# A change to a kernel

A Trainium2 kernel in Tile. Each change is traced through the code before it is run; then its result is given, and at the end why.

## The inputs

From the reference program:

~~~python
D_MODEL = 1024
BATCH = 1
SEQ = 1024
DEPTH = 2
MIX_WIDTH = D_MODEL
MLA_WIDTH = D_MODEL // 2
SGU_WIDTH = D_MODEL // 4
POOL_WIDTH = D_MODEL // 4
MLA_HEADS = 4
V_HEAD = MLA_WIDTH // MLA_HEADS
QK_NOPE = 64
QK_ROPE = 32
QK_HEAD = QK_NOPE + QK_ROPE
Q_LORA = D_MODEL // 4
KV_LORA = D_MODEL // 8
ROPE_THETA = 10000.0
Q_BLOCK = 128
SGU_HEADS = 4
SGU_HEAD_DIM = SGU_WIDTH // SGU_HEADS
CHUNK = 128
POOL_WINDOWS = (2, 4, 8, 16)
POOL_GROUPS = len(POOL_WINDOWS)
POOL_GROUP_DIM = POOL_WIDTH // POOL_GROUPS
IN_WIDTH = Q_LORA + KV_LORA + QK_ROPE + 2 * SGU_WIDTH + POOL_WIDTH
FFN_HIDDEN = -(-8 * D_MODEL // (3 * 256)) * 256
EPS = 1e-6
kernel_name = "hybrid_mla_sgu_pool_block"
_drawn_inputs = setup_inputs
def setup_inputs(seed: int = 0) -> dict:
    key = jax.random.key(seed)
    ks = jax.random.split(key, 24)
    f32 = jnp.float32
    def dense(k, shape, fan_in):
        return jax.random.normal(k, shape, f32) * fan_in ** -0.5
    def gain(k, shape):
        return 1.0 + 0.01 * jax.random.normal(k, shape, f32)
    x = jax.random.normal(ks[0], (BATCH, SEQ, D_MODEL), f32)
    start = jax.random.randint(ks[1], (BATCH, 1), 0, 4096, dtype=jnp.int32)
    positions = start + jnp.arange(SEQ, dtype=jnp.int32)[None, :]
    return {
        "x": x,
        "positions": positions,
        "g_mix_norm": gain(ks[2], (DEPTH, D_MODEL)),
        "w_in": dense(ks[3], (DEPTH, D_MODEL, IN_WIDTH), D_MODEL),
        "g_q_lat": gain(ks[4], (DEPTH, Q_LORA)),
        "w_q_up": dense(ks[5], (DEPTH, Q_LORA, MLA_HEADS * QK_HEAD), Q_LORA),
        "g_kv_lat": gain(ks[6], (DEPTH, KV_LORA)),
        "w_kv_up": dense(ks[7], (DEPTH, KV_LORA, MLA_HEADS * (QK_NOPE + V_HEAD)), KV_LORA),
        "g_q_head": gain(ks[8], (DEPTH, QK_HEAD)),
        "g_k_head": gain(ks[9], (DEPTH, QK_HEAD)),
        "g_sgu_v": gain(ks[10], (DEPTH, SGU_WIDTH)),
        "w_spatial": dense(ks[11], (DEPTH, SGU_HEADS, CHUNK, CHUNK), CHUNK),
        "b_spatial": 1.0 + 0.01 * jax.random.normal(ks[12], (DEPTH, SGU_HEADS, CHUNK), f32),
        "w_pool": dense(ks[13], (DEPTH, POOL_GROUPS, POOL_GROUP_DIM, POOL_GROUP_DIM), POOL_GROUP_DIM),
        "pool_scale": 1.0 + 0.1 * jax.random.normal(ks[14], (DEPTH, POOL_WIDTH), f32),
        "g_out_mla": gain(ks[15], (DEPTH, MLA_WIDTH)),
        "g_out_sgu": gain(ks[16], (DEPTH, SGU_WIDTH)),
        "g_out_pool": gain(ks[17], (DEPTH, POOL_WIDTH)),
        "w_out": dense(ks[18], (DEPTH, MIX_WIDTH, D_MODEL), MIX_WIDTH),
        "g_ffn_norm": gain(ks[19], (DEPTH, D_MODEL)),
        "w_gate": dense(ks[20], (DEPTH, D_MODEL, FFN_HIDDEN), D_MODEL),
        "w_up": dense(ks[21], (DEPTH, D_MODEL, FFN_HIDDEN), D_MODEL),
        "w_down": dense(ks[22], (DEPTH, FFN_HIDDEN, D_MODEL), FFN_HIDDEN),
    }
def setup_inputs(seed=0):
    import zlib
    import numpy as np
    out = dict(_drawn_inputs(seed))
    spreads = {}
    factors = {'g_mix_norm': 4.443,
     'g_q_lat': 8.0,
     'g_kv_lat': 5.007,
     'g_q_head': 8.0,
     'g_k_head': 8.0,
     'g_sgu_v': 52.609,
     'b_spatial': 40.169,
     'g_out_mla': 22.897,
     'g_out_sgu': 30.277,
     'g_out_pool': 31.849,
     'g_ffn_norm': 7.823}
    for name, (base, spread) in spreads.items():
        noise = np.random.default_rng([zlib.crc32(name.encode()), seed]).standard_normal(out[name].shape)
        drawn = base * np.exp(spread * noise) if base else spread * noise
        out[name] = __import__('jax').numpy.asarray(drawn.astype(out[name].dtype))
    for name, factor in factors.items():
        out[name] = (out[name] * factor).astype(out[name].dtype)
    return out
~~~

## The kernel

This version passes the check below.

~~~python
import math
from contextlib import ExitStack
import numpy as np
import concourse.bass as bass
import concourse.tile as tile
from concourse import mybir
from concourse._compat import with_exitstack
F32 = mybir.dt.float32
F32R = mybir.dt.float32r
I32 = mybir.dt.int32
AF = mybir.ActivationFunctionType
ALU = mybir.AluOpType
AX = mybir.AxisListType
PSUM = bass.MemoryType.PSUM
P = 128
L = 2
T = 1024
D = 1024
NK = D // P
TH = 512
NH = 4
QK = 96
NOPE = 64
ROPE = 32
VH = 128
FT = 22
GROUPS = [2, 4, 4, 4, 4, 4]
EPS = 1e-6
SCALE = 1.0 / math.sqrt(QK)
NEG = -3.0e38
C_MIX, C_FFN, C_OUT, C_LAT, C_Q, C_K, C_B, C_PS = 0, 8, 16, 24, 27, 28, 29, 33
NCOL = 35
def _pieces(n):
    from fractions import Fraction
    pi = Fraction(314159265358979323846264338327950288419716939937510582097494459230781640628620899, 10 ** 80)
    v = 1 / (2 * pi)
    out = []
    for _ in range(n):
        e = math.floor(math.log2(float(v)))
        q = Fraction(2) ** (e - 11)
        c = (v // q) * q
        out.append(float(c))
        v -= c
    return out
TURN = _pieces(5)
INV_FREQ = (1.0 / (np.float32(10000.0) ** (np.arange(16, dtype=np.float32) / np.float32(16)))).astype(np.float32)
MAGIC = 1.5 * 2.0 ** 23
@with_exitstack
def trunk_kernel(ctx, tc, xin, pos, cols, w1, w2, w3, wq, wkv, gsgu, grope, wsp, wpl, wo, wg, wu, wd2, wd4,
                 ident_in, keep_in, caus_in, invf_in, cnt_in, out):
    nc = tc.nc
    V, S, G, PE = nc.vector, nc.scalar, nc.gpsimd, nc.tensor
    def pool(name, bufs, **kw):
        return ctx.enter_context(tc.tile_pool(name=name, bufs=bufs, **kw))
    cst = pool("cst", 1)
    sb = pool("sb", 1)
    mmp = pool("mmp", 4, space=PSUM)
    sp = pool("sp", 2, space=PSUM)
    tp = pool("tp", 1, space=PSUM)
    op = pool("op", 1, space=PSUM)
    cnt = [0]
    def nm(s):
        cnt[0] += 1
        return f"{s}{cnt[0]}"
    def sbt(tag, shape, bufs, dt=F32):
        return sb.tile([P] + list(shape), dt, tag=tag, bufs=bufs, name=nm(tag))
    def big(shape=(2, 512), dt=F32):
        return sbt("xin", shape, 16, dt)
    def kvact(shape=(2, 512), dt=F32):
        return sbt("kv", shape, 10, dt)
    def two():
        return sbt("two", (512,), 3)
    def tmp3(shape):
        return sbt("tmp3", shape, 2)
    def small(n=8):
        return sbt("sm", (8,), 24)[:, :n]
    def mm():
        return mmp.tile([P, 512], F32, tag="mm", name=nm("mm"))
    def tb():
        return tp.tile([P, 512], F32, tag="t", name=nm("t"))
    def const(shape, src, name, dt=F32):
        t = cst.tile([P] + list(shape), dt, tag=name, name=name)
        nc.sync.dma_start(t, src)
        return t
    xt = {}
    for hf in range(2):
        for k in range(NK):
            xt[hf, k] = cst.tile([P, TH], F32, tag=f"x{hf}_{k}", name=f"x{hf}_{k}")
    col = []
    for l in range(L):
        col.append(const((NCOL,), cols[l], f"col{l}"))
    for k in range(NK):
        nc.sync.dma_start(xt[0, k], xin[k, 0])
        if k == 0:
            pass
    ident = const((P,), ident_in, "ident")
    for k in range(NK):
        nc.scalar.dma_start(xt[1, k], xin[k, 1])
    caus = const((P,), caus_in, "caus")
    keep = const((P,), keep_in, "keep")
    cntt = const((2, 16), cnt_in, "cntt")
    invf = const((16,), invf_in, "invf")
    post = const((8,), pos, "post", I32)
    half = cst.tile([P, 8], F32, tag="half", name="half")
    V.memset(half, -0.5)
    cosT = cst.tile([P, 8, 16], F32, tag="cosT", name="cosT")
    sinT = cst.tile([P, 8, 16], F32, tag="sinT", name="sinT")
    halo = cst.tile([P, 2, 16], F32, tag="halo", name="halo")
    def rsqrt(t, n):
        G.tensor_tensor(t, t, half[:, :n], op=ALU.pow)
    def split_w(dram, n):
        raw = sbt("wraw", (512,), 3)
        nc.sync.dma_start(raw[:, :n], dram)
        hl = sbt("whl", (2, 512), 4, F32R)
        S.copy(hl[:, 0, :n], raw[:, :n])
        V.tensor_tensor(hl[:, 1, :n], raw[:, :n], hl[:, 0, :n].bitcast(F32), op=ALU.subtract)
        return hl
    def split_scaled(hl, src, g):
        S.activation(hl[:, 0, :], src, AF.Copy, scale=g)
        V.scalar_tensor_tensor(hl[:, 1, :], src, g, hl[:, 0, :].bitcast(F32), op0=ALU.mult, op1=ALU.subtract)
    def mm3(ps, a, b, asl, bsl, first, last):
        PE.matmul(ps, lhsT=a[:, 0, asl], rhs=b[:, 0, bsl], start=first, stop=False)
        PE.matmul(ps, lhsT=a[:, 0, asl], rhs=b[:, 1, bsl], start=False, stop=False)
        PE.matmul(ps, lhsT=a[:, 1, asl], rhs=b[:, 0, bsl], start=False, stop=last)
    def sumsq(acc, src, first):
        if first:
            S.activation(acc, src, AF.Square)
        else:
            q = two()
            S.activation(q, src, AF.Square)
            V.tensor_add(acc, acc, q)
    def col_stats(acc, n):
        t = tb()
        for j in range(4):
            PE.transpose(t[:, j * P:(j + 1) * P], acc[:, j * P:(j + 1) * P], ident)
        r = small(4)
        V.reduce_sum(r, t.rearrange("p (j f) -> p j f", j=4), axis=AX.X)
        V.tensor_scalar(r, r, 1.0 / n, EPS, op0=ALU.mult, op1=ALU.add)
        rsqrt(r, 4)
        return r
    def row_bcast(r):
        t = tb()
        for j in range(4):
            PE.transpose(t[:, j * P:(j + 1) * P], r[:, j:j + 1].to_broadcast([P, P]), ident)
        o = sbt("rrow", (512,), 2)
        S.copy(o, t)
        return o
    def rope_tables():
        ang = two()[:, :128].rearrange("p (a b) -> p a b", a=8)
        pf = small(8)
        V.tensor_copy(pf, post)
        V.tensor_tensor(ang, pf.unsqueeze(2).to_broadcast([P, 8, 16]),
                        invf.unsqueeze(1).to_broadcast([P, 8, 16]), op=ALU.mult)
        ang = ang.rearrange("p a b -> p (a b)")
        ah = sbt("two", (512,), 3, F32R)
        V.tensor_copy(ah[:, :128], ang)
        ahf = ah[:, :128].bitcast(F32)
        V.tensor_tensor(ang, ang, ahf, op=ALU.subtract)
        pr = big((8, 128))
        rd = big((8, 128))
        tot = two()[:, :128]
        parts = [(ahf, c) for c in TURN[:4]] + [(ang, c) for c in TURN[:4]]
        for j, (a, c) in enumerate(parts):
            V.tensor_scalar(pr[:, j, :], a, c, None, op0=ALU.mult)
        def frac(p, r):
            V.tensor_scalar(r, p, MAGIC, None, op0=ALU.add)
            V.tensor_scalar(r, r, MAGIC, None, op0=ALU.subtract)
            V.tensor_tensor(p, p, r, op=ALU.subtract)
        frac(pr, rd)
        frac(pr, rd)
        V.reduce_sum(tot, pr.rearrange("p j f -> p f j"), axis=AX.X)
        for a, c in ((ahf, TURN[4]), (ang, TURN[4])):
            V.scalar_tensor_tensor(tot, a, c, tot, op0=ALU.mult, op1=ALU.add)
        r = rd[:, 0, :]
        frac(tot, r)
        S.activation(sinT.rearrange("p a b -> p (a b)"), tot, AF.Sin, scale=6.283185)
        V.tensor_scalar(tot, tot, 0.25, None, op0=ALU.add)
        frac(tot, r)
        S.activation(cosT.rearrange("p a b -> p (a b)"), tot, AF.Sin, scale=6.283185)
    def layer_consts(l):
        w = {}
        w["wq"] = const((2, 384), wq[l], "wq")
        w["wkv"] = const((768,), wkv[l], "wkv")
        w["gsgu"] = const((256,), gsgu[l], "gsgu")
        w["grope"] = const((2, 32), grope[l], "grope")
        w["wpl"] = const((2, 128), wpl[l], "wpl")
        w["wsp"] = const((4, 128), wsp[l], "wsp")
        V.tensor_tensor(w["wsp"], w["wsp"], keep.unsqueeze(1).to_broadcast([P, 4, P]), op=ALU.mult)
        return w
    def gcol(l, base, k, n=P):
        return col[l][:n, base + k:base + k + 1]
    def zin(l, hf, k):
        hl = sbt("zi", (2, 512), 2, F32R)
        split_scaled(hl, xt[hf, k], gcol(l, C_MIX, k))
        return hl
    def z1(l, hf):
        acc = sbt("acc", (512,), 3)
        ps = []
        for k in range(NK):
            sumsq(acc, xt[hf, k], k == 0)
            a = zin(l, hf, k)
            w = split_w(w1[l, k], 416)
            for t in range(4):
                if k == 0:
                    ps.append(mm())
                mm3(ps[t][:, :416], a, w, slice(t * P, (t + 1) * P), slice(0, 416), k == 0, k == NK - 1)
        r = col_stats(acc, D)
        lats = []
        ss = small(8)
        for t in range(4):
            lat = sbt("lat", (416,), 4)
            S.copy(lat, ps[t][:, :416])
            q = two()
            S.activation(q[:, :256], lat[:, :256], AF.Square, accum_out=ss[:, t:t + 1])
            S.activation(q[:, 256:384], lat[:, 256:384], AF.Square, accum_out=ss[:, 4 + t:5 + t])
            lats.append(lat)
        c = small(8)
        r2 = small(4)
        V.tensor_tensor(r2, r, r, op=ALU.mult)
        V.scalar_tensor_tensor(c[:, 0:4], ss[:, 0:4], 1.0 / 256, r2, op0=ALU.mult, op1=ALU.mult)
        V.scalar_tensor_tensor(c[:, 4:8], ss[:, 4:8], 1.0 / 128, r2, op0=ALU.mult, op1=ALU.mult)
        V.tensor_scalar(c, c, EPS, None, op0=ALU.add)
        rsqrt(c, 8)
        V.tensor_tensor(c[:, 0:4], c[:, 0:4], r, op=ALU.mult)
        V.tensor_tensor(c[:, 4:8], c[:, 4:8], r, op=ALU.mult)
        return lats, r, c
    def mla_proj(l, hf, w, lats, r, c, kts, vts, qts):
        for t in range(4):
            lat = lats[t]
            qk = big((8, 96))
            V.tensor_scalar(qk[:, 4:8, 64:96], lat[:, 384:416].unsqueeze(1).to_broadcast([P, 4, 32]),
                            r[:, t:t + 1], None, op0=ALU.mult)
            S.activation(lat[:, 0:256], lat[:, 0:256], AF.Copy, scale=c[:, t:t + 1])
            S.activation(lat[:, 256:384], lat[:, 256:384], AF.Copy, scale=c[:, 4 + t:5 + t])
            tps = tb()
            for j in range(3):
                PE.transpose(tps[:, j * P:(j + 1) * P], lat[:, j * P:(j + 1) * P], ident)
            lt = tmp3((3, 128))
            V.tensor_tensor(lt, tps[:, :384].rearrange("p (a b) -> p a b", a=3),
                            col[l][:, C_LAT:C_LAT + 3].unsqueeze(2).to_broadcast([P, 3, P]), op=ALU.mult)
            pq = mm()
            PE.matmul(pq[:, :384], lhsT=lt[:, 0, :], rhs=w["wq"][:, 0, :], start=True, stop=False)
            PE.matmul(pq[:, :384], lhsT=lt[:, 1, :], rhs=w["wq"][:, 1, :], start=False, stop=True)
            S.copy(qk[:, 0:4, :].rearrange("p a b -> p (a b)"), pq[:, :384])
            pk = mm()
            PE.matmul(pk[:, :256], lhsT=lt[:, 2, :], rhs=w["wkv"][:, 0:256], start=True, stop=True)
            V.tensor_copy(qk[:, 4:8, 0:64], pk[:, :256].rearrange("p (a b) -> p a b", a=4))
            pv = mm()
            PE.matmul(pv, lhsT=lt[:, 2, :], rhs=w["wkv"][:, 256:768], start=True, stop=True)
            pair = hf * 2 + t // 2
            if t % 2 == 0:
                vts[pair] = kvact()
                kts[pair] = kvact((4, 256))
                qts[pair] = kvact((4, 256)) if hf == 0 else big((4, 256))
            S.copy(vts[pair][:, t % 2, :], pv)
            sq = tmp3((8, 96))
            S.activation(sq, qk, AF.Square)
            rs = small(8)
            V.reduce_sum(rs, sq, axis=AX.X)
            V.tensor_scalar(rs, rs, 1.0 / QK, EPS, op0=ALU.mult, op1=ALU.add)
            rsqrt(rs, 8)
            V.tensor_tensor(qk, qk, rs.unsqueeze(2).to_broadcast([P, 8, QK]), op=ALU.mult)
            xr = qk[:, :, 64:96]
            V.tensor_tensor(qk[:, 0:4, 64:96], qk[:, 0:4, 64:96],
                            w["grope"][:, 0:1, :].to_broadcast([P, 4, 32]), op=ALU.mult)
            V.tensor_tensor(qk[:, 4:8, 64:96], qk[:, 4:8, 64:96],
                            w["grope"][:, 1:2, :].to_broadcast([P, 4, 32]), op=ALU.mult)
            tt = hf * 4 + t
            rt = tmp3((3, 8, 32))
            cb = cosT[:, tt:tt + 1, :].to_broadcast([P, 8, 16])
            sb_ = sinT[:, tt:tt + 1, :].to_broadcast([P, 8, 16])
            V.tensor_tensor(rt[:, 0, :, 0:16], xr[:, :, 0:16], cb, op=ALU.mult)
            V.tensor_tensor(rt[:, 0, :, 16:32], xr[:, :, 16:32], cb, op=ALU.mult)
            V.tensor_tensor(rt[:, 1, :, 0:16], xr[:, :, 16:32], sb_, op=ALU.mult)
            V.tensor_tensor(rt[:, 1, :, 16:32], xr[:, :, 0:16], sb_, op=ALU.mult)
            V.tensor_tensor(xr[:, :, 0:16], rt[:, 0, :, 0:16], rt[:, 1, :, 0:16], op=ALU.subtract)
            V.tensor_tensor(xr[:, :, 16:32], rt[:, 0, :, 16:32], rt[:, 1, :, 16:32], op=ALU.add)
            for j, (dst, cc) in enumerate(((qts[pair], C_Q), (kts[pair], C_K))):
                tq = tb()
                for h in range(4):
                    PE.transpose(tq[:QK, h * P:(h + 1) * P], qk[:, 4 * j + h, :], ident)
                S.activation(dst[:QK, :, (t % 2) * P:(t % 2 + 1) * P],
                             tq[:QK].rearrange("p (a b) -> p a b", a=4), AF.Copy, scale=gcol(l, cc, 0, QK))
    def z2(l, hf):
        ps = []
        for k in range(NK):
            a = zin(l, hf, k)
            w = split_w(w2[l, k], 512)
            for t in range(4):
                if k == 0:
                    ps.append(mm())
                mm3(ps[t], a, w, slice(t * P, (t + 1) * P), slice(0, 512), k == 0, k == NK - 1)
        uvs = []
        for pr in range(2):
            uv = big((2, 512))
            for j in range(2):
                S.copy(uv[:, j, :], ps[2 * pr + j])
            uvs.append(uv)
        return uvs
    def sgu(l, hf, w, uvs, r, mix):
        ss = small(4)
        for t in range(4):
            q = two()
            S.activation(q[:, :256], uvs[t // 2][:, t % 2, 256:512], AF.Square, accum_out=ss[:, t:t + 1])
        c = small(4)
        V.tensor_tensor(c, r, r, op=ALU.mult)
        V.scalar_tensor_tensor(c, ss, 1.0 / 256, c, op0=ALU.mult, op1=ALU.mult)
        V.tensor_scalar(c, c, EPS, None, op0=ALU.add)
        rsqrt(c, 4)
        V.tensor_tensor(c, c, r, op=ALU.mult)
        sg = small(4)
        for pr in range(2):
            uv = uvs[pr]
            for j in range(2):
                t = 2 * pr + j
                V.scalar_tensor_tensor(uv[:, j, 256:512], uv[:, j, 256:512], c[:, t:t + 1], w["gsgu"],
                                       op0=ALU.mult, op1=ALU.mult)
            pz = mm()
            for h in range(4):
                PE.matmul(pz[:, h * P:(h + 1) * P], lhsT=w["wsp"][:, h, :],
                          rhs=uv[:, :, 256 + h * 64:256 + (h + 1) * 64], start=True, stop=True)
            zc = two()
            V.tensor_tensor(zc.rearrange("p (h x) -> p h x", h=4), pz.rearrange("p (h x) -> p h x", h=4),
                            col[l][:, C_B:C_B + 4].unsqueeze(2).to_broadcast([P, 4, P]), op=ALU.add)
            zv = zc.rearrange("p (h c x) -> p h c x", h=4, c=2)
            for j in range(2):
                t = 2 * pr + j
                u = uv[:, j, 0:256].rearrange("p (h x) -> p h x", h=4)
                V.scalar_tensor_tensor(u, zv[:, :, j, :], r[:, t:t + 1], u, op0=ALU.mult, op1=ALU.mult)
                S.activation(uv[:, j, 256:512], uv[:, j, 0:256], AF.Square, accum_out=sg[:, t:t + 1])
        V.tensor_scalar(sg, sg, 1.0 / 256, EPS, op0=ALU.mult, op1=ALU.add)
        rsqrt(sg, 4)
        for t in range(4):
            u = uvs[t // 2][:, t % 2, 0:256]
            V.tensor_scalar(u, u, sg[:, t:t + 1], None, op0=ALU.mult)
        for f in range(2):
            tps = tb()
            for t in range(4):
                PE.transpose(tps[:, t * P:(t + 1) * P], uvs[t // 2][:, t % 2, f * P:(f + 1) * P], ident)
            mix[4 + f] = big((2, 512), F32R)
            split_scaled(mix[4 + f], tps, gcol(l, C_OUT, 4 + f))
    def z3(l, hf, r):
        ps = [mm(), mm()]
        for k in range(NK):
            a = zin(l, hf, k)
            w = split_w(w3[l, k], 256)
            for f in range(2):
                mm3(ps[f], w, a, slice(f * P, (f + 1) * P), slice(0, 512), k == 0, k == NK - 1)
        rr = row_bcast(r)
        pins = []
        for f in range(2):
            pin = sbt("pin", (528,), 2)
            if hf == 0:
                V.memset(pin[:, 0:16], 0.0)
            else:
                V.tensor_copy(pin[:, 0:16], halo[:, f, :])
            V.tensor_tensor(pin[:, 16:528], ps[f], rr, op=ALU.mult)
            if hf == 0:
                V.tensor_copy(halo[:, f, :], pin[:, 512:528])
            pins.append(pin)
        return pins
    def pool_mix(l, hf, w, pins, mix):
        acc = sbt("acc", (512,), 3)
        for f in range(2):
            pin = pins[f]
            sums = tmp3((528,))
            more = tmp3((528,))
            V.tensor_add(sums[:, 1:528], pin[:, 1:528], pin[:, 0:527])
            if f == 0:
                V.tensor_add(more[64:128, 3:528], sums[64:128, 3:528], sums[64:128, 1:526])
            else:
                V.tensor_add(more[:, 3:528], sums[:, 3:528], sums[:, 1:526])
                V.tensor_add(sums[:, 7:528], more[:, 7:528], more[:, 3:524])
                V.tensor_add(more[64:128, 15:528], sums[64:128, 15:528], sums[64:128, 7:520])
            wins = ((2, 4), (8, 16))[f]
            o = 16
            if hf == 0:
                for src, lo in ((sums, 0), (more, 64)):
                    s16 = src[lo:lo + 64, 16:32]
                    V.tensor_tensor(s16, s16, cntt[lo:lo + 64, f, :], op=ALU.mult)
                    V.tensor_tensor(pin[lo:lo + 64, 16:32], s16, pin[lo:lo + 64, 16:32], op=ALU.subtract)
                o = 32
            for src, lo, win in ((sums, 0, wins[0]), (more, 64, wins[1])):
                V.scalar_tensor_tensor(pin[lo:lo + 64, o:528], src[lo:lo + 64, o:528], 1.0 / win,
                                       pin[lo:lo + 64, o:528], op0=ALU.mult, op1=ALU.subtract)
            py = mm()
            PE.matmul(py, lhsT=w["wpl"][:, f, :], rhs=pin[:, 16:528], start=True, stop=True)
            S.activation(pin[:, 16:528], py, AF.Copy, scale=gcol(l, C_PS, f))
            sumsq(acc, pin[:, 16:528], f == 0)
        rc = col_stats(acc, 256)
        rr = row_bcast(rc)
        for f in range(2):
            y = pins[f][:, 16:528]
            V.tensor_tensor(y, y, rr, op=ALU.mult)
            mix[6 + f] = big((2, 512), F32R)
            split_scaled(mix[6 + f], y, gcol(l, C_OUT, 6 + f))
    def attention(l, hf, kts, vts, qts, mix):
        acc = sbt("acc", (512,), 3)
        for h in range(4):
            po = op.tile([P, 512], F32, tag="o", name=nm("o"))
            for ii in range(4):
                i = hf * 4 + ii
                nk = (i + 1) * P
                nch = (nk + 511) // 512
                qT = qts[i // 2][:QK, h, (i % 2) * P:(i % 2 + 1) * P]
                nmx = small(2)
                ps = []
                for c in range(nch):
                    s = sp.tile([P, 512], F32, tag="s", name=nm("s"))
                    w = min(512, nk - c * 512)
                    for o in range(0, w, 256):
                        n = min(256, w - o)
                        PE.matmul(s[:, o:o + n], lhsT=qT, rhs=kts[(c * 512 + o) // 256][:QK, h, :n],
                                  start=True, stop=True)
                    if c == nch - 1:
                        V.tensor_tensor(s[:, w - P:w], s[:, w - P:w], caus, op=ALU.add)
                    V.tensor_reduce(nmx[:, c:c + 1], s[:, :w], axis=AX.X, op=ALU.max, negate=True)
                    ps.append((s, w))
                b = small(1)
                if nch == 2:
                    V.tensor_scalar(b, nmx[:, 0:1], nmx[:, 1:2], SCALE, op0=ALU.min, op1=ALU.mult)
                else:
                    V.tensor_scalar(b, nmx[:, 0:1], SCALE, None, op0=ALU.mult)
                p = big((1024,))
                sm = small(2)
                for c, (s, w) in enumerate(ps):
                    S.activation(p[:, c * 512:c * 512 + w], s[:, :w], AF.Exp, bias=b, scale=SCALE,
                                 accum_out=sm[:, c:c + 1])
                if nch == 2:
                    V.tensor_tensor(sm[:, 0:1], sm[:, 0:1], sm[:, 1:2], op=ALU.add)
                V.reciprocal(sm[:, 0:1], sm[:, 0:1])
                V.tensor_scalar(p[:, :nk], p[:, :nk], sm[:, 0:1], None, op0=ALU.mult)
                for j0 in range(0, i + 1, 4):
                    nj = min(4, i + 1 - j0)
                    tps = tb()
                    for j in range(nj):
                        PE.transpose(tps[:, j * P:(j + 1) * P], p[:, (j0 + j) * P:(j0 + j + 1) * P], ident)
                    pt = sbt("pt", (512,), 2)
                    if j0 == 0:
                        S.copy(pt[:, :nj * P], tps[:, :nj * P])
                    else:
                        V.tensor_copy(pt[:, :nj * P], tps[:, :nj * P])
                    for j in range(nj):
                        jj = j0 + j
                        PE.matmul(po[:, ii * P:(ii + 1) * P], lhsT=vts[jj // 2][:, jj % 2, h * P:(h + 1) * P],
                                  rhs=pt[:, j * P:(j + 1) * P], start=jj == 0, stop=jj == i)
            o = two()
            S.copy(o, po)
            sumsq(acc, o, h == 0)
            mix[h] = big((2, 512), F32R)
            split_scaled(mix[h], o, gcol(l, C_OUT, h))
        return row_bcast(col_stats(acc, 512))
    def out_half(l, hf, part, mix, rr=None, acc=None):
        k0 = 0 if part else 4
        for d in range(NK):
            w = split_w(wo[l, d, part], 512)
            ps = mm()
            for k in range(4):
                mm3(ps, w, mix[k0 + k], slice(k * P, (k + 1) * P), slice(0, 512), k == 0, k == 3)
            x = xt[hf, d]
            if rr is None:
                V.tensor_add(x, x, ps)
            else:
                q = two()
                V.tensor_tensor(q, ps, rr, op=ALU.mult)
                V.tensor_add(x, x, q)
                sumsq(acc, x, d == 0)
    def norm2(l, hf, acc):
        rr = row_bcast(col_stats(acc, D))
        xn = []
        for k in range(NK):
            q = two()
            V.scalar_tensor_tensor(q, xt[hf, k], gcol(l, C_FFN, k), rr, op0=ALU.mult, op1=ALU.mult)
            hl = big((2, 512), F32R)
            S.copy(hl[:, 0, :], q)
            V.tensor_tensor(hl[:, 1, :], q, hl[:, 0, :].bitcast(F32), op=ALU.subtract)
            xn.append(hl)
        return xn
    def ffn(l, xns):
        f0 = 0
        full = slice(0, 512)
        for g, ng in enumerate(GROUPS):
            lastg = g == len(GROUPS) - 1
            acts = {}
            for f in range(f0, f0 + ng):
                sl = []
                for mat in range(2):
                    dram = (wg, wu)[mat]
                    ws = [split_w(dram[l, f, kh], 512) for kh in range(2)]
                    for hf in range(2):
                        ps = mm()
                        for k in range(NK):
                            mm3(ps, ws[k // 4], xns[hf][k], slice((k % 4) * P, (k % 4 + 1) * P), full,
                                k == 0, k == NK - 1)
                        if mat == 0:
                            a = sbt("sl", (512,), 3)
                            S.activation(a, ps, AF.Silu)
                            sl.append(a)
                        else:
                            a = sl[hf]
                            V.tensor_tensor(a, ps, a, op=ALU.mult)
                            hl = kvact((2, 512), F32R)
                            S.copy(hl[:, 0, :], a)
                            V.tensor_tensor(hl[:, 1, :], a, hl[:, 0, :].bitcast(F32), op=ALU.subtract)
                            acts[hf, f - f0] = hl
            for hfs in (((0,), (1,)) if lastg else ((0, 1),)):
                for d in range(NK):
                    src = wd2[l, d] if g == 0 else wd4[l, g - 1, d]
                    w = split_w(src, ng * P)
                    for hf in hfs:
                        ps = mm()
                        for j in range(ng):
                            mm3(ps, w, acts[hf, j], slice(j * P, (j + 1) * P), full, j == 0, j == ng - 1)
                        V.tensor_add(xt[hf, d], xt[hf, d], ps)
                        if lastg and l == L - 1:
                            nc.sync.dma_start(out[d, hf], xt[hf, d])
            f0 += ng
    for l in range(L):
        w = layer_consts(l)
        kts, vts, qts = {}, {}, {}
        xns = []
        for hf in range(2):
            mix = {}
            lats, r, c = z1(l, hf)
            if l == 0 and hf == 0:
                rope_tables()
            mla_proj(l, hf, w, lats, r, c, kts, vts, qts)
            uvs = z2(l, hf)
            sgu(l, hf, w, uvs, r, mix)
            pins = z3(l, hf, r)
            pool_mix(l, hf, w, pins, mix)
            out_half(l, hf, 0, mix)
            rr = attention(l, hf, kts, vts, qts, mix)
            acc = sbt("acc", (512,), 3)
            out_half(l, hf, 1, mix, rr, acc)
            xns.append(norm2(l, hf, acc))
        ffn(l, xns)
_ORDER = ["x", "pos", "cols", "w1", "w2", "w3", "wq", "wkv", "gsgu", "grope", "wsp", "wpl", "wo", "wg", "wu",
          "wd2", "wd4", "ident", "keep", "caus", "invf", "cnt"]
def _layout(i):
    f = np.float32
    a = {k: np.asarray(v) for k, v in i.items()}
    o = {}
    o["x"] = a["x"][0].T.reshape(NK, P, 2, TH).transpose(0, 2, 1, 3)
    o["pos"] = a["positions"][0].reshape(8, P).T
    cols = np.zeros((L, P, NCOL), f)
    cols[:, :, C_MIX:C_MIX + 8] = a["g_mix_norm"].reshape(L, 8, P).transpose(0, 2, 1)
    cols[:, :, C_FFN:C_FFN + 8] = a["g_ffn_norm"].reshape(L, 8, P).transpose(0, 2, 1)
    gout = np.concatenate([a["g_out_mla"], a["g_out_sgu"], a["g_out_pool"]], 1)
    cols[:, :, C_OUT:C_OUT + 8] = gout.reshape(L, 8, P).transpose(0, 2, 1)
    cols[:, :, C_LAT:C_LAT + 2] = a["g_q_lat"].reshape(L, 2, P).transpose(0, 2, 1)
    cols[:, :, C_LAT + 2] = a["g_kv_lat"]
    cols[:, :, C_Q:C_Q + 2] = 1.0
    cols[:, :NOPE, C_Q] = a["g_q_head"][:, :NOPE]
    cols[:, :NOPE, C_K] = a["g_k_head"][:, :NOPE]
    cols[:, :, C_B:C_B + 4] = a["b_spatial"].transpose(0, 2, 1)
    cols[:, :, C_PS:C_PS + 2] = a["pool_scale"].reshape(L, 2, P).transpose(0, 2, 1)
    o["cols"] = cols
    wi = a["w_in"].reshape(L, NK, P, -1)
    o["w1"] = wi[..., 0:416]
    o["w2"] = wi[..., 416:928]
    o["w3"] = wi[..., 928:1184]
    o["wq"] = a["w_q_up"].reshape(L, 2, P, 384).transpose(0, 2, 1, 3)
    kv = a["w_kv_up"].reshape(L, P, NH, NOPE + VH)
    o["wkv"] = np.concatenate([kv[..., :NOPE].reshape(L, P, 256), kv[..., NOPE:].reshape(L, P, 512)], 2)
    o["gsgu"] = np.broadcast_to(a["g_sgu_v"][:, None, :], (L, P, 256))
    gr = np.stack([a["g_q_head"][:, NOPE:], a["g_k_head"][:, NOPE:]], 1)
    o["grope"] = np.broadcast_to(gr[:, None], (L, P, 2, ROPE))
    o["wsp"] = a["w_spatial"].transpose(0, 3, 1, 2)
    wpl = np.zeros((L, P, 2, P), f)
    for g in range(4):
        s = (g % 2) * 64
        wpl[:, s:s + 64, g // 2, s:s + 64] = a["w_pool"][:, g]
    o["wpl"] = wpl
    wo = a["w_out"].reshape(L, 2, 4, P, NK, P).transpose(0, 4, 1, 3, 2, 5)[:, :, ::-1]
    o["wo"] = wo.reshape(L, NK, 2, P, 512)
    for n, s in (("wg", "w_gate"), ("wu", "w_up")):
        o[n] = a[s].reshape(L, 2, 4, P, FT, P).transpose(0, 4, 1, 3, 2, 5).reshape(L, FT, 2, P, 512)
    wd = a["w_down"].reshape(L, FT, P, NK, P)
    o["wd2"] = wd[:, :2].transpose(0, 3, 2, 1, 4).reshape(L, NK, P, 256)
    o["wd4"] = wd[:, 2:].reshape(L, 5, 4, P, NK, P).transpose(0, 1, 4, 3, 2, 5).reshape(L, 5, NK, P, 512)
    o["ident"] = np.eye(P, dtype=f)
    s, t = np.arange(P)[:, None], np.arange(P)[None, :]
    o["keep"] = (t >= s).astype(f)
    o["caus"] = np.where(t > s, f(NEG), f(0)).astype(f)
    o["invf"] = np.broadcast_to(INV_FREQ, (P, 16))
    t1 = np.arange(1, 17, dtype=f)
    cnt = np.zeros((P, 2, 16), f)
    for g, win in enumerate((2, 4, 8, 16)):
        cnt[(g % 2) * 64:(g % 2) * 64 + 64, g // 2, :] = f(1) / np.minimum(t1, f(win))
    o["cnt"] = cnt
    return [np.ascontiguousarray(o[k]) for k in _ORDER]
def kernel(**inputs):
    import concourse.bacc as bacc
    from concourse.bass_utils import run_bass_kernel_spmd
    nc = bacc.Bacc("TRN2", target_bir_lowering=False, num_devices=1, dynamic_dma_scratch_size=1024)
    arrays, args = {}, []
    for name, a in zip(_ORDER, _layout(inputs)):
        arrays[f"in_{name}_dram"] = a
        args.append(nc.dram_tensor(f"in_{name}_dram", a.shape, mybir.dt.from_np(a.dtype), kind="ExternalInput").ap())
    args.append(nc.dram_tensor("out_dram", (NK, 2, P, TH), F32, kind="ExternalOutput").ap())
    with tile.TileContext(nc) as tc:
        trunk_kernel(tc, *args)
    r = run_bass_kernel_spmd(nc, [arrays], core_ids=[0])
    o = r.results[0]["out_dram"]
    return np.ascontiguousarray(o.transpose(0, 2, 1, 3).reshape(D, T).T[None])
~~~

## The check

Each version is built for the chip and then run in the instruction-level simulator with its race detector on. The run must end, and the outputs must be finite and agree with the reference within bounds. A version can fail by a data race, a semaphore race, a deadlock, NaN or inf, wrong values, a read of memory that it has not written, or a refusal by the build. The simulator fills memory that was never written with NaN and refuses most reads of bytes that still belong to an earlier tile. Tile gives a tile its slot at its first write; tiles of one tag take their slots in the order in which the code first writes them, while other ready work may be reordered; a deadlock over slots is found when the kernel is built. The race detector takes semaphore waits and drains, with what follows from them, as order. Queue order serves between TensorE's matmuls and transposes, except in the row-tile case below; on another engine it does not order a compute instruction's write after an earlier compute instruction's read, whatever the distance. It also counts as data races, when nothing orders them, two engines on one PSUM bank and 32-partition quadrant, reads included; two matmuls from different row tiles of one tiling mode into one bank and quadrant; and two Pool instructions in which different Q7 cores both read or both write the same 16 partitions, the cores being counted from each operand's start partition. A wait on an engine's compute instruction covers its earlier compute instructions. Most reads of SBUF or PSUM bytes last written under another tensor's name are refused, padding included.

## Change 1, to the kernel above

~~~diff
--- before.py
+++ after.py
@@ -69,7 +69,7 @@
     def kvact(shape=(2, 512), dt=F32):
         return sbt("kv", shape, 10, dt)
     def two():
-        return sbt("two", (512,), 3)
+        return sbt("two", (512,), 4)
     def tmp3(shape):
         return sbt("tmp3", shape, 2)
     def small(n=8):
@@ -108,12 +108,12 @@
     halo = cst.tile([P, 2, 16], F32, tag="halo", name="halo")
     def rsqrt(t, n):
         G.tensor_tensor(t, t, half[:, :n], op=ALU.pow)
-    def split_w(dram, n):
+    def split_w(dram, n, eng=None):
         raw = sbt("wraw", (512,), 3)
         nc.sync.dma_start(raw[:, :n], dram)
         hl = sbt("whl", (2, 512), 4, F32R)
         S.copy(hl[:, 0, :n], raw[:, :n])
-        V.tensor_tensor(hl[:, 1, :n], raw[:, :n], hl[:, 0, :n].bitcast(F32), op=ALU.subtract)
+        (eng or G).tensor_tensor(hl[:, 1, :n], raw[:, :n], hl[:, 0, :n].bitcast(F32), op=ALU.subtract)
         return hl
     def split_scaled(hl, src, g):
         S.activation(hl[:, 0, :], src, AF.Copy, scale=g)
@@ -128,7 +128,7 @@
         else:
             q = two()
             S.activation(q, src, AF.Square)
-            V.tensor_add(acc, acc, q)
+            G.tensor_tensor(acc, acc, q, op=ALU.add)
     def col_stats(acc, n):
         t = tb()
         for j in range(4):
@@ -142,7 +142,7 @@
         t = tb()
         for j in range(4):
             PE.transpose(t[:, j * P:(j + 1) * P], r[:, j:j + 1].to_broadcast([P, P]), ident)
-        o = sbt("rrow", (512,), 2)
+        o = sbt("rrow", (512,), 3)
         S.copy(o, t)
         return o
     def rope_tables():
@@ -152,7 +152,7 @@
         V.tensor_tensor(ang, pf.unsqueeze(2).to_broadcast([P, 8, 16]),
                         invf.unsqueeze(1).to_broadcast([P, 8, 16]), op=ALU.mult)
         ang = ang.rearrange("p a b -> p (a b)")
-        ah = sbt("two", (512,), 3, F32R)
+        ah = sbt("two", (512,), 4, F32R)
         V.tensor_copy(ah[:, :128], ang)
         ahf = ah[:, :128].bitcast(F32)
         V.tensor_tensor(ang, ang, ahf, op=ALU.subtract)
@@ -435,7 +435,7 @@
                     tps = tb()
                     for j in range(nj):
                         PE.transpose(tps[:, j * P:(j + 1) * P], p[:, (j0 + j) * P:(j0 + j + 1) * P], ident)
-                    pt = sbt("pt", (512,), 2)
+                    pt = sbt("pt", (512,), 3)
                     if j0 == 0:
                         S.copy(pt[:, :nj * P], tps[:, :nj * P])
                     else:
@@ -493,7 +493,7 @@
                             mm3(ps, ws[k // 4], xns[hf][k], slice((k % 4) * P, (k % 4 + 1) * P), full,
                                 k == 0, k == NK - 1)
                         if mat == 0:
-                            a = sbt("sl", (512,), 3)
+                            a = two()
                             S.activation(a, ps, AF.Silu)
                             sl.append(a)
                         else:
@@ -519,21 +519,30 @@
         w = layer_consts(l)
         kts, vts, qts = {}, {}, {}
         xns = []
-        for hf in range(2):
-            mix = {}
-            lats, r, c = z1(l, hf)
-            if l == 0 and hf == 0:
-                rope_tables()
-            mla_proj(l, hf, w, lats, r, c, kts, vts, qts)
-            uvs = z2(l, hf)
-            sgu(l, hf, w, uvs, r, mix)
-            pins = z3(l, hf, r)
-            pool_mix(l, hf, w, pins, mix)
-            out_half(l, hf, 0, mix)
-            rr = attention(l, hf, kts, vts, qts, mix)
-            acc = sbt("acc", (512,), 3)
-            out_half(l, hf, 1, mix, rr, acc)
-            xns.append(norm2(l, hf, acc))
+        mix = ({}, {})
+        la, ra, ca = z1(l, 0)
+        if l == 0:
+            rope_tables()
+        mla_proj(l, 0, w, la, ra, ca, kts, vts, qts)
+        lb, rb, cb = z1(l, 1)
+        uva = z2(l, 0)
+        mla_proj(l, 1, w, lb, rb, cb, kts, vts, qts)
+        rra = attention(l, 0, kts, vts, qts, mix[0])
+        sgu(l, 0, w, uva, ra, mix[0])
+        pina = z3(l, 0, ra)
+        pool_mix(l, 0, w, pina, mix[0])
+        uvb = z2(l, 1)
+        rrb = attention(l, 1, kts, vts, qts, mix[1])
+        out_half(l, 0, 0, mix[0])
+        sgu(l, 1, w, uvb, rb, mix[1])
+        pinb = z3(l, 1, rb)
+        pool_mix(l, 1, w, pinb, mix[1])
+        acca = sbt("acc", (512,), 3)
+        out_half(l, 0, 1, mix[0], rra, acca)
+        out_half(l, 1, 0, mix[1])
+        accb = sbt("acc", (512,), 3)
+        out_half(l, 1, 1, mix[1], rrb, accb)
+        xns = [norm2(l, 0, acca), norm2(l, 1, accb)]
         ffn(l, xns)
 _ORDER = ["x", "pos", "cols", "w1", "w2", "w3", "wq", "wkv", "gsgu", "grope", "wsp", "wpl", "wo", "wg", "wu",
           "wd2", "wd4", "ident", "keep", "caus", "invf", "cnt"]
~~~

### Trace

1. The hunks, in the diff's order.
   - `two()`: 3 to 4 buffers.
   - `split_w`: the low-half subtract moves from Vector to Pool, with an unused `eng` argument. Tags `wraw` and `whl`.
   - `sumsq`: the add moves to Pool. Tags `acc` and `two`.
   - `rrow`: 2 to 3 buffers.
   - `ah` in `rope_tables`: its bufs value follows `two` to 4.
   - `pt`: 2 to 3 buffers.
   - ffn's `sl` tile becomes `two()`, so tag `sl` disappears.
   - The layer body interleaves both halves and touches `xin` (16), `kv` (10), `rrow`, `acc`, `lat`, `pin`, `mm`, `sm`, `xt` and `halo`.

2. Space. All four affected tags hold 512 floats, 2 KiB per partition. `two`, `rrow` and `pt` each gain one (+6 KiB) and `sl` loses three (−6 KiB). The net is 0 bytes, and PSUM stays at 4+2+1+1 = 8 banks.

3. Pool operands. `(eng or G).tensor_tensor(hl[:, 1, :n], raw[:, :n], hl[:, 0, :n].bitcast(F32), op=ALU.subtract)` touches only SBUF tiles, and so does `G.tensor_tensor(acc, acc, q, op=ALU.add)`. In `sumsq`, `src` is read by Scalar alone. The Trainium skill's PSUM page bars GpSimd from PSUM, and no operand here lies there. The output is float32r, as it was on Vector. The skill does not say that Pool lacks this dtype, so a small doubt about the builder stays.

4. Could Pool's cores collide? Every Pool operand (`hl`, `raw`, `acc`, `q`, and `t` and `half` in `rsqrt`) starts at partition 0 and covers 128 partitions. Core k therefore meets only partitions 16k to 16k+15 in every instruction. The running `acc` add reads what the same core wrote, and Tile tracks the dependencies through the tile accesses. `raw` is now read by Scalar and Pool, and both accessors gate its release. No cross-core pair exists.

5. Bytes in `split_w`. DMA writes `raw[:, :n]`, Scalar writes `hl[:, 0, :n]`, and Pool reads exactly those and writes `hl[:, 1, :n]`. With n = 416, 512, 256 or `ng * P`, `mm3` reads inside n. Nothing unwritten is read.

6. Does `xin` fit in 16 in the new order? The reckoning follows program order.
   - `rope_tables` and the `qk` tiles are transient.
   - `uva` is 2. The second `mla_proj` adds two `qts` from `big((4, 256))`: 4 live.
   - attention 0 adds `mix[0][0..3]`: 8, with p transient.
   - sgu 0 adds 2 and frees `uva` (8). `pool_mix` adds 2: 10.
   - `uvb` makes 12.
   - attention 1, head 0: 12 plus p. At head 3: 12 + 3 mix tiles + one p = 16, so p runs in a single slot.
   - `mix[1][3]` comes after head 3's last p has been transposed and the last `qT` has been read. Live then: 8 + 2 + 4 = 14.
   - `out_half(l, 0, 0, mix[0])` frees 4: 10. sgu 1 adds 2 and frees `uvb`: 10. `pool_mix` makes 12.
   - The remaining `out_half` calls free all 12, and `norm2` twice makes 8 and then 16.
   
   The peak is exactly 16, at head 3 of attention 1. Each p there can be freed by earlier code alone: its transposes go through `tps` to `pt`.

7. Must slots rotate in strict order, making p wait for a long-lived neighbour? Tile allocates from a free pool. The earlier layout also relies on this, since `xns[0]` held 8 slots while p tiles cycled. A cyclic wait would need a tile whose slot is freed only by later code, and step 6 finds none.

8. `rrow`, 3 buffers. `rra` lives from attention 0 to `out_half(l, 0, 1, ...)`. z3's and `pool_mix`'s rows for half 0 come and go. `rrb` is second, z3's row for half 1 is third and is freed by the multiply into `pin`, and `pool_mix`'s row takes its place. The peak is 3. Both `norm2` rows come after `rra` and `rrb` have ended.

9. `kv`, 10 buffers. Half 0 takes 2 v, 2 k and 2 q; half 1 takes 2 v and 2 k, for 10. All are first written before attention 0, and none needs an eleventh. ffn's `acts` come after attention 1, whose reads release the tiles. Group 0 then uses 2·2 = 4 and later groups use 8.

10. Other tags.
    - `lat`: `z1(l, 1)` stands after `mla_proj(l, 0, ...)`, so 4 at a time.
    - `pin`: `pool_mix` for half 0 ends before z3 for half 1.
    - `acc`: attention's, `pool_mix`'s and then `acca` with `accb` reach 2 together.
    - `sm`: `ra`, `rb`, `ca` and `cb` plus a handful, below 24.
    - `mm`: `z1(l, 1)` drains its four banks into `lat` before z2 takes four. z2 copies its banks into `uv` before the next user.
    - `tb`, `sp` and `op` are used and released inside each function.

11. `two` with 4. In `rope_tables`, `ang`, `ah` and `tot` are 3. In ffn each mat 0 makes two tiles, one per half, and mat 1 reads both with `V.tensor_tensor(a, ps, a, op=ALU.mult)`. The next f needs two more, so 4 suffices. `ah` and the activations have equal byte sizes.

12. Data order between halves. `xt[0, k]` is read by z1, z2 and z3 of half 0, and all stand before `out_half(l, 0, 0, mix[0])`. `xt[1, k]` is read by z1, z2 and z3 of half 1, before `out_half(l, 1, 0, mix[1])`. `halo` is written in z3 for half 0 and read in z3 for half 1. Attention 0 reads pairs 0 and 1; attention 1 reads pairs 0 to 3, all filled by then. `rope_tables` precedes the first `mla_proj`. `mix[hf]` entries 4 to 7 are set before part 0, and 0 to 3 before part 1. `acca` and `accb` begin with the Square at d == 0 and end complete in `norm2`.

13. Values. In both layers the arithmetic per half is the same; what changed is the engine of `split_w`'s subtract and of `sumsq`'s add, and the order of independent work. The two updates to `xt` keep their order, part 0 before part 1. Pool's subtract and add are fp32, so the low half of each weight keeps its purpose.

14. Weighing. The riskiest new access is the single free `xin` slot for p at head 3 of attention 1, closed by `PE.transpose(tps[:, j * P:(j + 1) * P], p[...], ident)`, which ends each p before the next is written. What remains is Pool writing float32r, against which no printed line speaks. The forecast is a pass.

Verdict before the run: it passes the check (chance of passing: 87 in 100).

### Result

The version passed the check.

## Why change 1 passed

A near version deadlocked:

~~~text
DeadlockException: Deadlock detected!
Tile wpl_8121 (needed by I-8122, InstDMACopy from kernel.py::83) is waiting for a slot of tag 'wpl' (without tag= or offset=, a tile's tag is its name) of pool 'cst' (bufs=1); all of that tag's slots are held by wpl_134.
Tile pin1826_9708 (needed by I-9709, InstMemset from kernel.py::354) is waiting for a slot of tag 'pin' of pool 'sb' (bufs=2); all of that tag's slots are held by pin703_2980, pin704_2983.
Tile rrow702_2978 (needed by I-2979, InstTensorCopy from kernel.py::146) is waiting for a slot of tag 'rrow' of pool 'sb' (bufs=2); all of that tag's slots are held by rrow366_1570, rrow635_2641.
[cut]
~~~

From that version to this one:

~~~diff
--- before.py
+++ after.py
@@ -70,5 +70,5 @@
         return sbt("kv", shape, 10, dt)
     def two():
-        return sbt("two", (512,), 3)
+        return sbt("two", (512,), 4)
     def tmp3(shape):
         return sbt("tmp3", shape, 2)
@@ -143,5 +143,5 @@
         for j in range(4):
             PE.transpose(t[:, j * P:(j + 1) * P], r[:, j:j + 1].to_broadcast([P, P]), ident)
-        o = sbt("rrow", (512,), 2)
+        o = sbt("rrow", (512,), 3)
         S.copy(o, t)
         return o
@@ -153,5 +153,5 @@
                         invf.unsqueeze(1).to_broadcast([P, 8, 16]), op=ALU.mult)
         ang = ang.rearrange("p a b -> p (a b)")
-        ah = sbt("two", (512,), 3, F32R)
+        ah = sbt("two", (512,), 4, F32R)
         V.tensor_copy(ah[:, :128], ang)
         ahf = ah[:, :128].bitcast(F32)
@@ -436,5 +436,5 @@
                     for j in range(nj):
                         PE.transpose(tps[:, j * P:(j + 1) * P], p[:, (j0 + j) * P:(j0 + j + 1) * P], ident)
-                    pt = sbt("pt", (512,), 2)
+                    pt = sbt("pt", (512,), 3)
                     if j0 == 0:
                         S.copy(pt[:, :nj * P], tps[:, :nj * P])
@@ -494,5 +494,5 @@
                                 k == 0, k == NK - 1)
                         if mat == 0:
-                            a = sbt("sl", (512,), 3)
+                            a = two()
                             S.activation(a, ps, AF.Silu)
                             sl.append(a)
~~~

The deciding tag is `rrow`; `xin` and `kv` are filled to the last slot as well, but the message does not show them short. After the reorder, `rra = attention(l, 0, ...)` stays live until `out_half(l, 0, 1, mix[0], rra, acca)`, and `rrb` is made before `sgu(l, 1, ...)` and `pinb = z3(l, 1, rb)`. When `z3` for half 1 calls `row_bcast(r)`, a third row must exist beside the two. `o = sbt("rrow", (512,), 3)` gives it a slot. The multiply into `pin` then frees that slot for the row of `pool_mix`, so the peak is exactly 3.

The near version had 2. Its message says rrow702 waits while rrow366 and rrow635 hold all slots, which fits `rra` and `rrb`. pin703 and pin704 follow it in number, as the `pins` of that `z3` do. The last reader of `rra` stands later in the code. It likely cannot overtake, because its `mm` and `two` tiles come after those of `pool_mix` in tag order, and the rule is that tiles of one tag are first written in code order. The `wpl` and `pin1826` waits are likely layer 1 stuck behind this.

The rule of slots per tag comes from the section on the check and from the message. In the passing kernel before the change each half's `rr` was finished before the next half's `z3`, so two rows were enough. A build deadlock yields no program.

On a chip. No chip run of this version is shown, and a pass in the simulator leaves that open.

The trace in hindsight. Step 8 decided it: "The peak is 3", with `rra`, `rrb` and z3's row for half 1, the very tag the near version ran out of. Recounted: `xin` 12 + 3 + 1 = 16, `kv` 6 + 4 = 10, space 3 × 2 KiB added against 3 × 2 KiB removed. Step 14 names `xin` as the riskiest access; that count is also exact, and no run shows 15 buffers there (not run). Step 7 leans on free-pool allocation in the builder. The pass settles the doubt of step 3 about Pool writing float32r for the build and simulator only.

To carry over. When a reorder interleaves two halves, recount each tag's live tiles at every new first write, counting results kept for a reader that now stands later, as `rra` is across `z3` of the other half.
